# A change to a kernel

A Trainium2 kernel in raw Bass. Each change is traced through the code before it is run; then its result is given, and at the end why.

## The inputs

From the reference program:

~~~python
D_MODEL = 1024
BATCH = 1
SEQ = 1024
DEPTH = 1
DEC_BATCH = 8
DEC_SEQ = 8
PAST_LEN = 2048
PAGE_SIZE = 128
MIX_WIDTH = D_MODEL
DA_WIDTH = MIX_WIDTH // 2
DA_HEAD_DIM = 64
DA_HEADS = DA_WIDTH // (2 * DA_HEAD_DIM)
HG_WIDTH = MIX_WIDTH - DA_WIDTH
HG_EXPAND = 128
HG_HEADS = HG_WIDTH // HG_EXPAND
HG_DV = HG_WIDTH // HG_HEADS
HG_CHUNK = 64
Q_BLOCK = 128
N_GROUPS = 4
EXPERTS_PER_GROUP = 4
N_EXPERTS = N_GROUPS * EXPERTS_PER_GROUP
TOP_K_INNER = 2
EXPERT_FF = D_MODEL // 4
IN_COLS = 3 * DA_WIDTH + 4 * HG_WIDTH
EPS = 1e-6
NEG_INF = -1e30
kernel_name = "hymba_diffattn_hgrn2_hiermoe_step"
~~~

The reference program's inputs, by name, type and shape:

~~~text
x_prompt: float32 [1, 1024, 1024]
x_sample: float32 [8, 8, 1024]
cache_k: float32 [1, 160, 128, 4, 128]
cache_v: float32 [1, 160, 128, 4, 128]
state_hgrn: float32 [1, 8, 4, 128, 128]
page_table: int32 [8, 16]
norm1_w: float32 [1, 1024]
w_in: float32 [1, 1024, 3584]
q_norm_w: float32 [1, 64]
k_norm_w: float32 [1, 64]
lambda_q1: float32 [1, 64]
lambda_k1: float32 [1, 64]
lambda_q2: float32 [1, 64]
lambda_k2: float32 [1, 64]
subln_w: float32 [1, 128]
hg_lb: float32 [2, 512]
hg_norm_w: float32 [1, 128]
w_out: float32 [1, 1024, 1024]
norm2_w: float32 [1, 1024]
w_router_grp: float32 [1, 1024, 4]
b_router_grp: float32 [1, 4]
w_router_exp: float32 [1, 1024, 16]
b_router_exp: float32 [1, 16]
w_gate: float32 [1, 16, 1024, 256]
w_up: float32 [1, 16, 1024, 256]
w_down: float32 [1, 16, 256, 1024]
~~~

## The kernel

This version passes the check below. Parts that the changes do not touch are left out, as marked.

~~~python
from contextlib import ExitStack
import concourse.bass as bass
from concourse import mybir
F32 = mybir.dt.float32
I32 = mybir.dt.int32
U8 = mybir.dt.uint8
ALU = mybir.AluOpType
ACT = mybir.ActivationFunctionType
AX = mybir.AxisListType
D = 1024
KD = D // 128
SEQ = 1024
NT = SEQ // 128
DB, DS = 8, 8
NS = DB * DS
TOK = SEQ + NS
TILES = NT + 1
GROUPS = [(0, 384), (384, 384), (768, 320)]
HEADS = 4
PAGE = 128
PAGES = 16
PG = 4
# ... lines 23 to 28 stand in the diff
NEG = -1e30
LAM_INIT = 0.2
# ... lines 31 to 34 left out
class Steps:
    def __init__(self, eng, sem):
        self.eng, self.sem, self.n, self.turn, self.per = eng, sem, 0, 0, 0
    def __call__(self, ins):
        ins.then_inc(self.sem, 1)
        self.n += 1
    def wait(self):
        self.eng.wait_ge(self.sem, self.turn * self.per + self.n)
    def begin(self, turn, per):
        self.turn, self.per, self.start = turn, per, self.n
    def end(self, turns):
        assert self.n - self.start == self.per, (self.n - self.start, self.per)
        self.n = self.start + turns * self.per
        self.turn, self.per = 0, 0
def rows(t):
    return 128 if t < NT else NS
def cols(t):
    return slice(t * 128, t * 128 + rows(t))
def build(nc, a, out):
    with ExitStack() as ctx:
        m = Named()
        sb = lambda n, s, dt=F32: ctx.enter_context(nc.sbuf_tensor(n, s, dt))
        m.ident = sb("ident", [128, 128])
        m.ones = sb("ones", [128, 128])
# ... lines 59 to 62 left out
        m.n2w = sb("n2w", [128, KD])
# ... lines 64 to 69 left out
        m.lb1 = sb("lb1", [128, HEADS])
        m.mixT = sb("mixT", [128, KD, TOK])
# ... lines 72 to 77 stand in the diff
        hgrn_phase(nc, a, out, m)
# ... lines 79 to 90 stand in the diff
                                                 act_func_set_id=LN_EXP_SET, ins=[], outs=[]))
def column(v, n):
    return v.rearrange("(p o) -> p o", o=1)
def norm_phase(nc, a, m):
    with ExitStack() as ctx:
        sb, sem = scope(nc, ctx)
        xb = sb("n_xb", [128, 2, D])
        junk = sb("n_junk", [128, D])
# ... lines 99 to 106 left out
        hs = sb("n_hs", [128, HEADS])
        x_in = [sem("n_x_in0"), sem("n_x_in1")]
        w_in = sem("n_w_in")
# ... lines 110 to 112 left out
        pool_step = sem("n_pool_step")
        transposed = sem("n_transposed")
# ... lines 115 to 120 stand in the diff
                 (m.n2w[:, :], a.norm2_w[0, :].rearrange("(c p) -> p c", p=128)),
                 (m.qw[0:64, :], column(a.q_norm_w[0, :], 64)),
# ... lines 123 to 131 left out
        def _(pool):
            step = Steps(pool, pool_step)
            for t, v in ((m.ident, 0.0), (m.ones, 1.0 / 128), (m.halves, 0.0), (m.causal, 0.0), (m.eps, EPS)):
                step(pool.memset(t[:, :], v))
            step(pool.memset(m.coef[:, 0:1], 1.0))
            step(pool.memset(m.qbd[:, :, :, :], 0.0))
            step.wait()
            step(pool.affine_select(out=m.ident[:, :], in_=m.ident[:, :], compare_op=ALU.not_equal, fill=1.0,
                                    base=0, pattern=[[-1, 128]], channel_multiplier=1))
            step(pool.affine_select(out=m.causal[:, :], in_=m.causal[:, :], compare_op=ALU.is_ge, fill=NEG,
                                    base=0, pattern=[[-1, 128]], channel_multiplier=1))
            step.wait()
            step(pool.memset(m.halves[0:64, 0:64], 1.0 / 64))
            step.wait()
            step(pool.memset(m.halves[64:128, 64:128], 1.0 / 64))
            step.wait()
        POOL_ALL = 11
        @block.sync
        def _(sp):
            def load(t, u, free):
                if free is not None:
                    sp.wait_ge(xs_ready, free)
                n = 128 if not isinstance(t, int) or t < NT else NS
                src = xp[t, :, :] if n == 128 else a.x_sample.rearrange("b t d -> (b t) d")
                sp.dma_start(xb[0:n, u, :], src).then_inc(x_in[u], 16)
            load(0, 0, None)
            load(1, 1, None)
            with nc.allow_non_contiguous_dma("small weight vectors"):
                for dst, src in SMALL:
                    sp.dma_start(dst, src).then_inc(w_in, 16)
            with sp.Fori(1, NT // 2) as j:
                for u in range(2):
                    load(j * 2 + u, u, j * 2 + u - 1)
            load(NT, 0, NT - 1)
# ... lines 166 to 249 left out
def attention_phase(nc, a, out, m):
    w_in_d = a.w_in[0, :, :].rearrange("(k p) c -> p k c", p=128)
    with ExitStack() as ctx:
        sb, sem = scope(nc, ctx)
# ... lines 254 to 267 left out
        w_in = [sem(f"a_w_in{n}") for n in "qkv"]
# ... lines 269 to 276 left out
        stored = sem("a_stored")
        saved = sem("a_saved")
        scored, max_ready, exp_done = sem("a_scored"), sem("a_max_ready"), sem("a_exp_done")
        a_ready, at_done, at_ready, av_done = sem("a_a_ready"), sem("a_at_done"), sem("a_at_ready"), sem("a_av_done")
# ... lines 281 to 286 stand in the diff
        def _(sp):
            kp = out.k_prompt[0, 0, :, :, :].rearrange("(t p) h e -> h p t e", p=128)
# ... lines 289 to 291 left out
            sp.sem_inc(stored, 1)
            with sp.Fori(0, HEADS) as h:
                for n, w in enumerate((wq, wk, wv)):
                    sp.wait_ge(projected[n] if n < 2 else v8_done, h + 1)
                    sp.dma_start(w[:, :, :], w_in_d[:, :, bass.ds(h * 128 + n * 512, 128)]).then_inc(w_in[n], 16)
                sp.wait_ge(v_ready, h + 1)
                sp.dma_start(vp[h, :, :, :], v[:, 0:NT, :]).then_inc(stored, 16)
                sp.dma_start(vs[h, :, :], v[0:NS, NT, :]).then_inc(stored, 16)
                sp.wait_ge(kt_ready, h + 1)
                sp.dma_start(kp[h, :, :, :], kt[:, 0:NT, :]).then_inc(stored, 16)
                sp.dma_start(ks[h, :, :], kt[0:NS, NT, :]).then_inc(stored, 16)
# ... lines 303 to 308 stand in the diff
                for mm in range(2):
                    o = m.qbd[64 * mm:64 * mm + 64, h, :, 8 * mm:8 * mm + 8]
                    i = qT[64 * mm:64 * mm + 64, SEQ:TOK].rearrange("p (b t) -> p b t", b=DB)
                    pool.tensor_copy(o, i).then_inc(saved, 1)
                    pool.wait_ge(saved, h * 3 + mm + 1 + 1)
                pool.wait_ge(k_ready, h + 1)
                pool.tensor_copy(m.kS[:, h, :], kT[:, SEQ:TOK]).then_inc(saved, 1)
                pool.wait_ge(saved, h * 3 + 3 + 1)
        @block.tensor
        def _(pe):
# ... lines 319 to 336 left out
            with pe.Fori(0, HEADS) as h:
# ... lines 338 to 358 left out
                def score(i):
                    L = (i + 1) * 128
# ... lines 361 to 390 left out
        def _(act):
# ... lines 392 to 394 left out
            with act.Fori(0, HEADS) as h:
# ... lines 396 to 409 left out
                def exps(i):
                    L = (i + 1) * 128
# ... lines 412 to 416 left out
                for i in range(NT):
                    act.wait_ge(at_done, h * NT + i + 1 + 1)
                    L = (i + 1) * 128
# ... lines 420 to 436 left out
        def _(dve):
            step = Steps(dve, dve_step)
            dve.sem_inc(head_done, 1)
            with dve.Fori(0, HEADS) as h:
# ... lines 441 to 456 left out
                def maxes(i):
                    L = (i + 1) * 128
# ... lines 459 to 466 left out
                for i in range(NT):
                    L = (i + 1) * 128
# ... lines 469 to 484 left out
def hgrn_phase(nc, a, out, m):
# ... lines 486 to 488 left out
    ORDER = ("f", "q", "v", "g")
    FIRST = {"q": 1536, "f": 2048, "v": 2560, "g": 3072}
    with ExitStack() as ctx:
        sb, sem = scope(nc, ctx)
# ... lines 493 to 501 left out
        sg, q, g, f, kk, lf, b, eb, qe, kd, oT, so, ro = (sb(f"h_{n}", [128, TOK]) for n in (
            "sg", "q", "g", "f", "kk", "lf", "b", "eb", "qe", "kd", "oT", "so", "ro"))
        E = sb("h_E", [128, 2, TOK])
        X = sb("h_X", [128, 2, TOK])
# ... lines 506 to 509 left out
        S = sb("h_S", [128, NT + 1, 128])
# ... lines 511 to 513 left out
        w_in = {n: sem(f"h_w_in_{n}") for n in ORDER}
# ... lines 515 to 517 left out
        s_in, stored = sem("h_s_in"), sem("h_stored")
# ... lines 519 to 527 left out
            "at_zero", "o_done", "o_squared", "o_meaned", "o_read", "ro_ready", "head_done"))
# ... lines 529 to 534 stand in the diff
            c = 1 << lv
            wd = TOK if lv < SAMPLE_LEVELS else SEQ
            x = t[:, 0:wd].rearrange("p (n two c) -> p n two c", two=2, c=c)
            n = wd // (2 * c)
            return x[:, :, 0, :], x[:, :, 1, :], x[:, :, 0, c - 1:c].to_broadcast([128, n, c])
        @block.sync
        def _(sp):
            state = a.state_hgrn[0, :, :, :, :].rearrange("b h k v -> h k b v")
            new = out.hgrn_sample[0, :, :, :, :].rearrange("b h k v -> h k b v")
            sp.sem_inc(stored, 1)
            with sp.Fori(0, HEADS) as h:
                for n in ORDER:
                    sp.wait_ge(v8_done if n == "v" else projected[n], h + 1)
                    sp.dma_start(w[n][:, :, :], w_in_d[:, :, bass.ds(h * 128 + FIRST[n], 128)]).then_inc(w_in[n], 16)
                sp.wait_ge(head_done, h + 1)
                sp.dma_start(Ss[:, :, :], state[h, :, :, :]).then_inc(s_in, 16)
                sp.wait_ge(s_ready, h * 2 + 2)
                sp.dma_start(out.hgrn_prompt[0, 0, h, :, :], S[:, NT, :]).then_inc(stored, 16)
                sp.dma_start(new[h, :, :, :], Sn[:, :, :]).then_inc(stored, 16)
# ... lines 554 to 559 stand in the diff
            pool.memset(keep[:, :], 1.0).then_inc(iota_done, 1)
            pool.wait_ge(iota_done, 4)
            pool.memset(keep[:, 0:SEQ].rearrange("p (n c) -> p n c", c=128)[:, :, 0:1], 0.0).then_inc(iota_done, 1)
            pool.memset(keep[:, SEQ:TOK].rearrange("p (n c) -> p n c", c=DS)[:, :, 0:1], 0.0).then_inc(iota_done, 1)
            with pool.Fori(0, HEADS) as h:
                pool.wait_ge(o_done, h + 1)
                pool.sem_inc(gate_pool, 1)
# ... lines 567 to 572 left out
                for lv in range(LEVELS):
# ... lines 574 to 577 left out
                    ke, _, _ = halves(kk, lv)
                    _, qo, _ = halves(q, lv)
                    ee, eo, _ = halves(E[:, u, :], lv)
                    xe, xo, _ = halves(X[:, u, :], lv)
# ... lines 582 to 584 left out
        def _(pe):
# ... lines 586 to 807 left out
def decode_phase(nc, a, out, m):
    KEYS = PAGES * PAGE
    with ExitStack() as ctx:
        sb, sem = scope(nc, ctx)
        pt = sb("d_pt", [1, DB * PAGES], I32)
# ... lines 813 to 816 left out
        KT = sb("d_KT", [128, 2, HEADS, PG * PAGE])
# ... lines 818 to 852 left out
        block = ctx.enter_context(nc.Block())
# ... lines 854 to 858 left out
        def requests(eng, unit):
            unit(0, 0, None)
            with eng.Fori(0, DB // 2 - 1) as i:
# ... lines 862 to 864 left out
        @block.sync
        def _(sp):
            sp.dma_start(pt[:, :], a.page_table.rearrange("(o b) n -> o (b n)", o=1)).then_inc(pt_in, 16)
            sp.wait_ge(pt_in, 16)
# ... lines 869 to 877 stand in the diff
                        if j == 0 and g == 0 and not early:
                            sp.wait_ge(av_done, b - 1)
                            sp.sem_inc(gate, 1)
                        sp.dma_start(K[:, s, j, :], kc[page, :, :]).then_inc(k_in[s], 16)
                        sp.dma_start(V[:, u, g * PG + j, :], vc[page, :, :]).then_inc(v_in[u], 16)
                sp.dma_start(Vn[:, u, :], out.v_sample[0, b, :, :, :].rearrange("t h e -> t (h e)")).then_inc(v_in[u], 16)
            load(0, 0, True)
            load(1, 1, True)
# ... lines 886 to 889 left out
        def _(pool):
            pool.memset(pat0[:, :], 0.0).then_inc(iota_done, 1)
            pool.memset(pat1[:, :], 0.0).then_inc(iota_done, 1)
            pool.iota(pr[:, :], [[0, 1]], base=0, channel_multiplier=1).then_inc(iota_done, 1)
            pool.iota(tk[:, :], [[1, DS]], base=0, channel_multiplier=0).then_inc(iota_done, 1)
            pool.wait_ge(iota_done, 4)
            for p, base in ((pat0, 0), (pat1, -DS)):
                v = p[:, :].rearrange("p (h t) -> p h t", h=HEADS)
                pool.affine_select(out=v, in_=v, compare_op=ALU.not_equal, fill=1.0, base=base,
                                   pattern=[[-32, HEADS], [-1, DS]], channel_multiplier=1).then_inc(iota_done, 1)
        @block.tensor
        def _(pe):
            def scores(b, u, first):
                for g in range(NPG):
                    pe.wait_ge(k_in[g % 2], (b * 2 + g // 2 + 1) * PG * 16)
                    for h in range(HEADS):
# ... lines 906 to 909 left out
                        for j in range(PG):
                            ins = pe.transpose(m.ps[:, 4 + h % 2, j * 128:j * 128 + 128],
# ... lines 912 to 1032 left out
def mix_phase(nc, a, m):
    NR = NG + NE
    with ExitStack() as ctx:
        sb, sem = scope(nc, ctx)
        wo = sb("m_wo", [128, KD, D])
        wr = sb("m_wr", [128, KD, NR])
        br = sb("m_br", [128, NR])
        xb = sb("m_xb", [128, 2, D])
        hs = sb("m_hs", [128, 2, D])
        ss = sb("m_ss", [128, 2])
        LG = sb("m_LG", [128, TILES, NR])
        place = sb("m_place", [128, TILES, EG])
# ... lines 1045 to 1050 stand in the diff
        mixed, h_ready, squared, hs_ready, transposed, evacuated, routed, logits = (sem(f"m_{n}") for n in (
# ... lines 1052 to 1057 stand in the diff
        wrg = a.w_router_grp[0, :, :].rearrange("(k p) n -> p k n", p=128)
# ... lines 1059 to 1065 stand in the diff
                src = xp[t, :, :] if t < NT else a.x_sample.rearrange("b t d -> (b t) d")
                sp.dma_start(xb[0:n, u, :], src).then_inc(x_in[u], 16)
                if t == 0:
                    for n in range(2):
                        sp.dma_start(wo[:, :, n * 512:n * 512 + 512], wo_d[:, :, n * 512:n * 512 + 512]).then_inc(wo_in[n], 16)
                    with nc.allow_non_contiguous_dma("small router weights"):
                        sp.dma_start(wr[:, :, 0:NG], wrg).then_inc(wr_in, 16)
# ... lines 1073 to 1083 stand in the diff
                u, n = t % 2, rows(t)
                for b in range(2):
                    if t == 0:
                        pe.wait_ge(wo_in[b], 16)
                    if t >= 2:
                        pe.wait_ge(h_ready, 2 * (t - 2) + b + 1)
                    for k in range(KD):
                        ins = pe.matmul(m.ps[0:n, 2 * u + b, :], m.mixT[:, k, cols(t)], wo[:, k, b * 512:b * 512 + 512],
                                        start=(k == 0), stop=(k == KD - 1))
                    ins.then_inc(mixed, 1)
            def route(t):
                u, n = t % 2, rows(t)
                pe.wait_ge(hs_ready, t + 1)
                for b in range(2):
                    if t >= 1:
                        pe.wait_ge(evacuated, 2 * (t - 1) + b + 1)
                    for c in range(4):
                        k = 4 * b + c
                        ins = pe.transpose(m.ps[:, 4 + b, c * 128:c * 128 + n], hs[0:n, u, k * 128:k * 128 + 128],
                                           m.ident[0:n, 0:n])
                    ins.then_inc(transposed, 1)
# ... lines 1105 to 1108 left out
                    pe.wait_ge(logits, t - 1)
                for k in range(KD):
# ... lines 1111 to 1121 stand in the diff
            step = Steps(act, act_step)
            for t in range(TILES):
                u, n = t % 2, rows(t)
# ... lines 1125 to 1130 stand in the diff
                step.wait()
                step(act.activation(ss[0:n, u:u + 1], ss[0:n, u:u + 1], ACT.Exp, scale=-0.5))
                step.wait()
                act.activation(hs[0:n, u, :], m.Y[0:n, t, :], ACT.Copy, scale=ss[0:n, u:u + 1]).then_inc(hs_ready, 1)
# ... lines 1135 to 1137 left out
            act.activation(w2[:, :], w2[:, :], ACT.Exp).then_inc(exp2_done, 1)
        @block.vector
        def _(dve):
            step = Steps(dve, dve_step)
            def add_x(t):
                u, n = t % 2, rows(t)
                dve.wait_ge(x_in[u], (t // 2 + 1) * 16)
                for b in range(2):
# ... lines 1146 to 1152 stand in the diff
                if t + 1 < TILES:
                    add_x(t + 1)
                for b in range(2):
                    dve.wait_ge(transposed, 2 * t + b + 1)
                    i = m.ps[:, 4 + b, :].rearrange("p (c n) -> p c n", c=4)[:, :, 0:n]
                    wn = m.n2w[:, 4 * b:4 * b + 4].unsqueeze(2).to_broadcast([128, 4, n])
                    dve.tensor_tensor(m.xT[:, 4 * b:4 * b + 4, cols(t)], i, wn, ALU.mult).then_inc(evacuated, 1)
# ... lines 1160 to 1162 left out
                dve.tensor_tensor(LG[0:n, t, :], m.ps[0:n, 6 + u, 0:NR], br[0:n, :], ALU.add).then_inc(logits, 1)
            dve.wait_ge(logits, TILES)
            wide = lambda x: x[:, :].unsqueeze(2).to_broadcast([128, TILES, EG])
            def do(ins):
                step(ins)
                step.wait()
# ... lines 1169 to 1182 left out
            do(dve.tensor_tensor(t16[:, :, :, :], E4, ohg[:, :, :].unsqueeze(3).to_broadcast([128, TILES, NG, EG]), ALU.mult))
            do(dve.tensor_reduce(es[:, :, :], t16[:, :, :, :].rearrange("p t g e -> p t e g"), AX.X, ALU.add))
            first_max(oh1, es[:, :, :], v1)
            do(dve.scalar_tensor_tensor(es[:, :, :], oh1[:, :, :], -BIG, es[:, :, :], ALU.mult, ALU.add))
            first_max(oh2, es[:, :, :], v2)
            do(dve.tensor_tensor(w2[:, :], v2[:, :], v1[:, :], ALU.subtract))
            dve.sem_inc(v_diff, 1)
# ... lines 1190 to 1287 stand in the diff
_OUTS = [("y_prompt", (1, SEQ, D)), ("y_sample", (DB, DS, D)), ("k_prompt", (1, 1, SEQ, HEADS, 128)),
         ("v_prompt", (1, 1, SEQ, HEADS, 128)), ("hgrn_prompt", (1, 1, HEADS, 128, 128)),
# ... lines 1290 to 1301 left out
    for name, shape in _OUTS:
# ... lines 1303 to 1306 left out
~~~

## The check

Each version is built for the chip and then run in the instruction-level simulator with its race detector on. The run must end, and the outputs must be finite and agree with the reference within bounds. A version can fail by a data race, a semaphore race, a deadlock, NaN or inf, wrong values, a read of memory that it has not written, or a refusal by the build. The simulator fills memory that was never written with NaN and refuses most reads of bytes that still belong to an earlier tile.

## Change 1, to the kernel above

~~~diff
--- before.py
+++ after.py
@@ -23,6 +23,9 @@
 NPG = PAGES // PG
 NE, NG, EG = 16, 4, 4
 FF = 256
+TOP = 2
+SLOTS = (TOP * 1088 - NE) // 128 + NE
+RING = 3
 LEVELS = 7
 SAMPLE_LEVELS = 3
 EPS = 1e-6
@@ -72,6 +75,9 @@
         m.xT = sb("xT", [128, KD, TOK])
         m.qbd = sb("qbd", [128, HEADS, DB, 32])
         m.kS = sb("kS", [128, HEADS, NS])
+        m.hn_rows = nc.dram_tensor("hn_rows", (TOK, D), F32, kind="Internal").ap()
+        m.slot_rows = nc.dram_tensor("slot_rows", (SLOTS * 128, 1), F32, kind="Internal").ap()
+        m.expert_rows = nc.dram_tensor("expert_rows", (SLOTS * 128, D), F32, kind="Internal").ap()
         m.ps = ctx.enter_context(nc.psum_tensor("ps", [128, 8, 512], F32))
         norm_phase(nc, a, m)
         attention_phase(nc, a, out, m)
@@ -79,12 +85,24 @@
         decode_phase(nc, a, out, m)
         with ExitStack() as late:
             m.Y = late.enter_context(nc.sbuf_tensor("Y", [128, TILES, D], F32))
-            m.gates = late.enter_context(nc.sbuf_tensor("gates", [128, TILES, NE], F32))
+            sb = lambda n, s, dt=F32: late.enter_context(nc.sbuf_tensor(n, s, dt))
+            m.w1 = sb("w1", [128, TILES])
+            m.w2 = sb("w2", [128, TILES])
+            m.pos1 = sb("pos1", [128, TILES], I32)
+            m.pos2 = sb("pos2", [128, TILES], I32)
+            m.slot_tok = sb("slot_tok", [128, SLOTS], I32)
+            m.tile_expert = sb("tile_expert", [1, SLOTS], I32)
+            m.tile_ring = sb("tile_ring", [1, SLOTS], I32)
+            m.cum = sb("cum", [1, NE], I32)
             mix_phase(nc, a, m)
             moe_phase(nc, a, out, m)
 def scope(nc, ctx):
     sb = lambda n, s, dt=F32: ctx.enter_context(nc.sbuf_tensor(n, s, dt))
-    sem = lambda n: ctx.enter_context(nc.semaphore(n))
+    made = []
+    def sem(n):
+        made.append(ctx.enter_context(nc.semaphore(n)))
+        return made[-1]
+    sem.made = made
     return sb, sem
 def load_ln_exp(nc, act):
     act.add_instruction(mybir.InstLoadActFuncSet(name=nc.get_next_instruction_name(), engine=mybir.EngineType.Activation,
@@ -115,6 +133,7 @@
         evacuated = sem("n_evacuated")
         small = sem("n_small")
         small_exp = sem("n_small_exp")
+        m.old_sems = sem.made
         block = ctx.enter_context(nc.Block())
         xp = a.x_prompt[0, :, :].rearrange("(t p) d -> t p d", p=128)
         SMALL = [(m.n1w[:, :], a.norm1_w[0, :].rearrange("(c p) -> p c", p=128)),
@@ -281,6 +300,7 @@
         o_squared, o_meaned, o_read, ro_ready = (sem(n) for n in ("a_o_squared", "a_o_meaned", "a_o_read", "a_ro_ready"))
         head_done = sem("a_head_done")
         act_step, dve_step = sem("a_act_step"), sem("a_dve_step")
+        old_sems, m.old_sems = m.old_sems, sem.made
         block = ctx.enter_context(nc.Block())
         flat = m.ps[:, :, :].rearrange("p b n -> p (b n)")
         @block.sync
@@ -303,6 +323,8 @@
             sp.wait_ge(stored, 64 * HEADS + 1)
         @block.gpsimd
         def _(pool):
+            for s in old_sems:
+                pool.sem_clear(s)
             pool.sem_inc(saved, 1)
             with pool.Fori(0, HEADS) as h:
                 pool.wait_ge(q_ready, h + 1)
@@ -529,6 +551,7 @@
         gate, gate_pool = sem("h_gate"), sem("h_gate_pool")
         mixed = sem("h_mixed")
         iota_done, setup_step, dve_step = sem("h_iota_done"), sem("h_setup_step"), sem("h_dve_step")
+        old_sems, m.old_sems = m.old_sems, sem.made
         block = ctx.enter_context(nc.Block())
         flat = m.ps[:, :, :].rearrange("p b n -> p (b n)")
         def halves(t, lv):
@@ -554,6 +577,8 @@
             sp.wait_ge(stored, 32 * HEADS + 1)
         @block.gpsimd
         def _(pool):
+            for s in old_sems:
+                pool.sem_clear(s)
             pool.iota(si[:, :], [[0, 128]], base=0, channel_multiplier=1).then_inc(iota_done, 1)
             pool.iota(ti[:, :], [[1, 128]], base=0, channel_multiplier=0).then_inc(iota_done, 1)
             pool.memset(S[:, 0, :], 0.0).then_inc(iota_done, 1)
@@ -869,9 +894,10 @@
             def load(b, u, early):
                 for g in range(NPG):
                     s = g % 2
-                    for j in range(PG):
-                        page = sp.value_load(pt[0:1, bass.ds(b * PAGES + g * PG + j, 1)], min_val=0,
-                                             max_val=a.cache_k.shape[1] - 1)
+                    _, pages = nc.values_load_multi_w_load_instructions(
+                        pt[0:1, bass.ds(b * PAGES + g * PG, PG)], engines=[mybir.EngineType.SP], min_val=0,
+                        max_val=a.cache_k.shape[1] - 1)
+                    for j, page in enumerate(pages):
                         if j == 0 and (not early or b * NPG + g >= 2):
                             sp.wait_ge(k_used, b * NPG + g - 1)
                             sp.sem_inc(gate, 1)
@@ -1045,6 +1071,21 @@
         gm, gz, tm, v1, v2, w1, w2 = (sb(f"m_{n}", [128, TILES]) for n in ("gm", "gz", "tm", "v1", "v2", "w1", "w2"))
         t4, ohg, oh1, oh2, es, ge = (sb(f"m_{n}", [128, TILES, EG]) for n in ("t4", "ohg", "oh1", "oh2", "es", "ge"))
         t16 = sb("m_t16", [128, TILES, NG, EG])
+        sel1, sel2, sel, pos = (sb(f"m_{n}", [128, TILES, NE]) for n in ("sel1", "sel2", "sel", "pos"))
+        pre = sb("m_pre", [128, TILES + 1, NE])
+        before = sb("m_before", [128, 128])
+        valid = sb("m_valid", [128, TILES])
+        tokf = sb("m_tokf", [128, TILES])
+        zero = sb("m_zero", [SLOTS, 128])
+        one16 = sb("m_one16", [128, NE])
+        cnt, tl, cumf, base = (sb(f"m_{n}", [128, NE]) for n in ("cnt", "tl", "cumf", "base"))
+        cnti, tli = sb("m_cnti", [128, NE], I32), sb("m_tli", [128, NE], I32)
+        posf = sb("m_posf", [128, 2, TILES])
+        tilef = sb("m_tilef", [1, SLOTS])
+        over = sb("m_over", [1, SLOTS, NE])
+        ef = sb("m_ef", [1, SLOTS])
+        third = sb("m_third", [1, SLOTS], I32)
+        rows_t = sb("m_rows_t", [SLOTS, 128])
         wo_in = [sem("m_wo_in0"), sem("m_wo_in1")]
         wr_in = sem("m_wr_in")
         x_in = [sem("m_x_in0"), sem("m_x_in1")]
@@ -1052,6 +1093,9 @@
             "mixed", "h_ready", "squared", "hs_ready", "transposed", "evacuated", "routed", "logits"))
         act_step, dve_step, pool_step = sem("m_act_step"), sem("m_dve_step"), sem("m_pool_step")
         shifted, exp_done, v_diff, exp2_done = (sem(f"m_{n}") for n in ("shifted", "exp_done", "v_diff", "exp2_done"))
+        hn_stored = [sem("m_hn_stored0"), sem("m_hn_stored1")]
+        zeroed, scattered, rows_in = (sem(f"m_{n}") for n in ("zeroed", "scattered", "rows_in"))
+        sel_ready, counted, pos_ready, rows_done = (sem(f"m_{n}") for n in ("sel_ready", "counted", "pos_ready", "rows_done"))
         block = ctx.enter_context(nc.Block())
         wo_d = a.w_out[0, :, :].rearrange("(k p) n -> p k n", p=128)
         xp = a.x_prompt[0, :, :].rearrange("(t p) d -> t p d", p=128)
@@ -1059,7 +1103,12 @@
         wre = a.w_router_exp[0, :, :].rearrange("(k p) n -> p k n", p=128)
         @block.sync
         def _(sp):
+            def store(t):
+                sp.wait_ge(hs_ready, t + 1)
+                sp.dma_start(m.hn_rows[t * 128:t * 128 + rows(t), :], hs[0:rows(t), t % 2, :]).then_inc(hn_stored[t % 2], 16)
             for t in range(TILES):
+                if t >= 2:
+                    store(t - 2)
                 u, n = t % 2, rows(t)
                 if t >= 2:
                     sp.wait_ge(h_ready, 2 * (t - 1))
@@ -1073,11 +1122,41 @@
                         sp.dma_start(wr[:, :, NG:NR], wre).then_inc(wr_in, 16)
                         sp.dma_start(br[:, 0:NG], a.b_router_grp[0, :].partition_broadcast(128)).then_inc(wr_in, 16)
                         sp.dma_start(br[:, NG:NR], a.b_router_exp[0, :].partition_broadcast(128)).then_inc(wr_in, 16)
+            store(TILES - 2)
+            store(TILES - 1)
+            sp.wait_ge(scattered, 16 * 2 * TILES)
+            sp.dma_start(rows_t[:, :], m.slot_rows.rearrange("(i p) o -> i (p o)", p=128)).then_inc(rows_in, 16)
+            sp.wait_ge(hn_stored[0], 16 * (TILES // 2 + 1))
+            sp.wait_ge(hn_stored[1], 16 * (TILES // 2))
         @block.gpsimd
         def _(pool):
-            pool.memset(LG[:, :, :], 0.0).then_inc(pool_step, 1)
+            step = Steps(pool, pool_step)
+            def do(ins):
+                step(ins)
+                step.wait()
+            do(pool.memset(LG[:, :, :], 0.0))
             for e in range(EG):
-                pool.memset(place[:, :, e:e + 1], float(EG - e)).then_inc(pool_step, 1)
+                do(pool.memset(place[:, :, e:e + 1], float(EG - e)))
+            do(pool.memset(before[:, :], 0.0))
+            do(pool.affine_select(out=before[:, :], in_=before[:, :], compare_op=ALU.is_ge, fill=1.0,
+                                  base=0, pattern=[[-1, 128]], channel_multiplier=1))
+            do(pool.memset(valid[:, :], 1.0))
+            do(pool.memset(valid[NS:128, NT:TILES], 0.0))
+            do(pool.memset(pre[:, 0, :], 0.0))
+            do(pool.memset(one16[:, :], 1.0))
+            do(pool.memset(zero[:, :], 0.0))
+            pool.dma_start(m.slot_rows.rearrange("(i p) o -> i (p o)", p=128), zero[:, :]).then_inc(zeroed, 16)
+            do(pool.iota(tokf[:, :], [[128, TILES]], base=0, channel_multiplier=1, allow_small_or_imprecise_dtypes=True))
+            do(pool.iota(tilef[:, :], [[1, SLOTS]], base=0, channel_multiplier=0, allow_small_or_imprecise_dtypes=True))
+            pool.wait_ge(zeroed, 16)
+            pool.wait_ge(pos_ready, 1)
+            for p in (m.pos1, m.pos2):
+                for t in range(TILES):
+                    n = rows(t)
+                    pool.indirect_dma_start(m.slot_rows, bass.IndirectOffsetOnAxis(ap=p[0:n, t:t + 1], axis=0),
+                                            tokf[0:n, t:t + 1], None).then_inc(scattered, 16)
+            pool.wait_ge(scattered, 16 * 2 * TILES)
+        POOL_ALL = EG + 10
         @block.tensor
         def _(pe):
             def project(t):
@@ -1111,11 +1190,21 @@
                     ins = pe.matmul(m.ps[0:n, 6 + u, 0:NR], m.xT[:, k, cols(t)], wr[:, k, :],
                                     start=(k == 0), stop=(k == KD - 1))
                 ins.then_inc(routed, 1)
+            def count():
+                pe.wait_ge(sel_ready, 1)
+                s = sel[:, :, :].rearrange("p t e -> p (t e)")
+                pe.matmul(m.ps[:, 0, 0:TILES * NE], before[:, :], s, start=True, stop=True)
+                pe.matmul(m.ps[:, 1, 0:TILES * NE], m.ones[:, :], s, start=True, stop=True).then_inc(counted, 1)
+            def turn_rows():
+                pe.wait_ge(rows_in, 16)
+                pe.transpose(m.ps[:, 2, 0:SLOTS], rows_t[:, :], m.ident[0:SLOTS, 0:SLOTS]).then_inc(rows_done, 1)
             project(0)
             for t in range(TILES):
                 if t + 1 < TILES:
                     project(t + 1)
                 route(t)
+            count()
+            turn_rows()
         @block.scalar
         def _(act):
             load_ln_exp(nc, act)
@@ -1125,6 +1214,7 @@
                 act.wait_ge(h_ready, 2 * t + 2)
                 if t >= 2:
                     act.wait_ge(transposed, 2 * (t - 1))
+                    act.wait_ge(hn_stored[u], 16 * (t // 2))
                 step(act.activation(hs[0:n, u, :], m.Y[0:n, t, :], ACT.Square, accum_out=ss[0:n, u:u + 1]))
                 step.wait()
                 step(act.activation(ss[0:n, u:u + 1], ss[0:n, u:u + 1], ACT.Ln, scale=1.0 / D, bias=m.eps[0:n, :]))
@@ -1146,7 +1236,7 @@
                     dve.wait_ge(mixed, 2 * t + b + 1)
                     c = slice(b * 512, b * 512 + 512)
                     dve.tensor_tensor(m.Y[0:n, t, c], m.ps[0:n, 2 * u + b, :], xb[0:n, u, c], ALU.add).then_inc(h_ready, 1)
-            dve.wait_ge(pool_step, 1 + EG)
+            dve.wait_ge(pool_step, POOL_ALL)
             add_x(0)
             for t in range(TILES):
                 u, n = t % 2, rows(t)
@@ -1190,98 +1280,268 @@
             dve.wait_ge(exp2_done, 1)
             do(dve.tensor_scalar(w1[:, :], w2[:, :], 1.0, None, ALU.add))
             do(dve.reciprocal(w1[:, :], w1[:, :]))
-            do(dve.tensor_tensor(w1[:, :], w1[:, :], gz[:, :], ALU.mult))
-            do(dve.tensor_tensor(w2[:, :], w2[:, :], w1[:, :], ALU.mult))
-            do(dve.tensor_tensor(oh1[:, :, :], oh1[:, :, :], wide(w1), ALU.mult))
-            do(dve.tensor_tensor(oh2[:, :, :], oh2[:, :, :], wide(w2), ALU.mult))
-            do(dve.tensor_tensor(ge[:, :, :], oh1[:, :, :], oh2[:, :, :], ALU.add))
-            do(dve.tensor_tensor(m.gates[:, :, :].rearrange("p t (g e) -> p t g e", g=NG),
-                                 ge[:, :, :].unsqueeze(2).to_broadcast([128, TILES, NG, EG]),
-                                 ohg[:, :, :].unsqueeze(3).to_broadcast([128, TILES, NG, EG]), ALU.mult))
+            do(dve.tensor_tensor(m.w1[:, :], w1[:, :], gz[:, :], ALU.mult))
+            do(dve.tensor_tensor(m.w2[:, :], w2[:, :], m.w1[:, :], ALU.mult))
+            ohg4 = ohg[:, :, :].unsqueeze(3).to_broadcast([128, TILES, NG, EG])
+            for s, oh in ((sel1, oh1), (sel2, oh2)):
+                do(dve.tensor_tensor(s[:, :, :].rearrange("p t (g e) -> p t g e", g=NG), ohg4,
+                                     oh[:, :, :].unsqueeze(2).to_broadcast([128, TILES, NG, EG]), ALU.mult))
+            do(dve.tensor_tensor(sel[:, :, :], sel1[:, :, :], sel2[:, :, :], ALU.add))
+            do(dve.tensor_tensor(sel[:, :, :], sel[:, :, :], valid[:, :].unsqueeze(2).to_broadcast([128, TILES, NE]), ALU.mult))
+            dve.sem_inc(sel_ready, 1)
+            dve.wait_ge(counted, 1)
+            for t in range(TILES):
+                do(dve.scalar_tensor_tensor(pre[:, t + 1, :], m.ps[:, 1, t * NE:t * NE + NE], 128.0, pre[:, t, :],
+                                            ALU.mult, ALU.add))
+            do(dve.tensor_scalar(cnti[:, :], pre[:, TILES, :], 127.0, None, ALU.add))
+            do(dve.tensor_scalar(tli[:, :], cnti[:, :], 7, None, ALU.logical_shift_right))
+            do(dve.tensor_copy(tl[:, :], tli[:, :]))
+            do(dve.tensor_tensor_scan(cumf[:, :], one16[:, :], tl[:, :], 0.0, ALU.mult, ALU.add))
+            do(dve.tensor_tensor(base[:, :], cumf[:, :], tl[:, :], ALU.subtract))
+            do(dve.tensor_scalar(base[:, :], base[:, :], 128.0, None, ALU.mult))
+            do(dve.tensor_tensor(pos[:, :, :], m.ps[:, 0, 0:TILES * NE].rearrange("p (t e) -> p t e", e=NE),
+                                 pre[:, 0:TILES, :], ALU.add))
+            do(dve.tensor_tensor(pos[:, :, :], pos[:, :, :], base[:, :].unsqueeze(1).to_broadcast([128, TILES, NE]), ALU.add))
+            for n, (s, p) in enumerate(((sel1, m.pos1), (sel2, m.pos2))):
+                do(dve.tensor_tensor(s[:, :, :], s[:, :, :], pos[:, :, :], ALU.mult))
+                do(dve.tensor_reduce(posf[:, n, :], s[:, :, :], AX.X, ALU.add))
+                do(dve.tensor_copy(p[:, :], posf[:, n, :]))
+            dve.sem_inc(pos_ready, 1)
+            do(dve.tensor_copy(m.cum[:, :], cumf[0:1, :]))
+            do(dve.tensor_tensor(over[:, :, :], tilef[:, :].unsqueeze(2).to_broadcast([1, SLOTS, NE]),
+                                 cumf[0:1, :].unsqueeze(1).to_broadcast([1, SLOTS, NE]), ALU.is_ge))
+            do(dve.tensor_reduce(ef[:, :], over[:, :, :], AX.X, ALU.add))
+            do(dve.tensor_scalar(ef[:, :], ef[:, :], float(NE - 1), None, ALU.min))
+            do(dve.tensor_copy(m.tile_expert[:, :], ef[:, :]))
+            do(dve.tensor_scalar(third[:, :], ef[:, :], 11.0, None, ALU.mult))
+            do(dve.tensor_scalar(third[:, :], third[:, :], 5, None, ALU.logical_shift_right))
+            do(dve.scalar_tensor_tensor(m.tile_ring[:, :], third[:, :], -3.0, ef[:, :], ALU.mult, ALU.add))
+            dve.wait_ge(rows_done, 1)
+            do(dve.tensor_copy(m.slot_tok[:, :], m.ps[:, 2, 0:SLOTS]))
 def moe_phase(nc, a, out, m):
     FC = FF // 128
+    EW = KD * 2 * FF
     with ExitStack() as ctx:
         sb, sem = scope(nc, ctx)
-        wg = sb("e_wg", [128, 2, KD, FF])
-        wu = sb("e_wu", [128, 2, KD, FF])
-        wd = sb("e_wd", [128, 2, FC, D])
-        sg = sb("e_sg", [128, 512])
-        hT = sb("e_hT", [128, FC, TOK])
-        w_in = [sem("e_w_in0"), sem("e_w_in1")]
-        up_done, silu_done, h_ready, down_done, added, stored = (sem(f"e_{n}") for n in (
-            "up_done", "silu_done", "h_ready", "down_done", "added", "stored"))
+        ring = sb("e_ring", [128, RING * (EW + FC * D)])
+        up_w = ring[:, 0:RING * EW].rearrange("p (r k f) -> p r k f", r=RING, k=KD)
+        down_w = ring[:, RING * EW:].rearrange("p (r f n) -> p (r f) n", r=RING, f=FC)
+        up_k = ring[:, 0:RING * EW].rearrange("p (r f) -> p r f", f=2 * FF)
+        spare = m.xT[:, :, :].rearrange("p k t -> p (k t)")
+        xg = spare[:, 0:2 * D].rearrange("p (u d) -> p u d", u=2)
+        xgT = spare[:, 2 * D:4 * D].rearrange("p (u k n) -> p u k n", u=2, k=KD)
+        oE = spare[:, 4 * D:6 * D].rearrange("p (u d) -> p u d", u=2)
+        hid = sb("e_hid", [128, 2, FF])
+        sg = sb("e_sg", [128, 2, FF])
+        hT = sb("e_hT", [128, 2, FF])
+        idx = sb("e_idx", [128, 2], I32)
+        back = m.mixT[:, :, :].rearrange("p k t -> p (k t)")[:, 0:8 * D].rearrange("p (s j d) -> p s j d", s=4, j=TOP)
+        w_in = [sem(f"e_w_in{r}") for r in range(RING)]
+        w_ready, tile_done = sem("e_w_ready"), sem("e_tile_done")
+        idx_ready, x_in, x_turned, xt_ready = sem("e_idx_ready"), [sem("e_x_in0"), sem("e_x_in1")], sem("e_x_turned"), sem("e_xt_ready")
+        up_done, silu_done, hid_ready, h_turned, ht_ready = (sem(f"e_{n}") for n in (
+            "up_done", "silu_done", "hid_ready", "h_turned", "ht_ready"))
+        down_done, o_left, o_right = sem("e_down_done"), sem("e_o_left"), sem("e_o_right")
+        o_stored = [sem("e_o_stored0"), sem("e_o_stored1")]
+        back_in = [sem(f"e_back_in{s}") for s in range(4)]
+        act_gate, pool_gate = sem("e_act_gate"), sem("e_pool_gate")
+        added1, added, y_stored = sem("e_added1"), sem("e_added"), sem("e_y_stored")
         block = ctx.enter_context(nc.Block())
         wg_d = a.w_gate[0, :, :, :].rearrange("e (k p) f -> e p k f", p=128)
         wu_d = a.w_up[0, :, :, :].rearrange("e (k p) f -> e p k f", p=128)
         wd_d = a.w_down[0, :, :, :].rearrange("e (k p) n -> e p k n", p=128)
-        NU = FC * len(GROUPS)
+        orow = m.expert_rows.rearrange("(i p) d -> i p d", p=128)
         @block.sync
         def _(sp):
-            def load(e, u):
-                sp.dma_start(wg[:, u, :, :], wg_d[e, :, :, :]).then_inc(w_in[u], 16)
-                sp.dma_start(wu[:, u, :, :], wu_d[e, :, :, :]).then_inc(w_in[u], 16)
-                sp.dma_start(wd[:, u, :, :], wd_d[e, :, :, :]).then_inc(w_in[u], 16)
-            load(0, 0)
-            load(1, 1)
-            with sp.Fori(1, NE // 2) as i:
+            def load(e, r):
+                sp.dma_start(up_w[:, r, :, 0:FF], wg_d[e, :, :, :]).then_inc(w_in[r], 16)
+                sp.dma_start(up_w[:, r, :, FF:2 * FF], wu_d[e, :, :, :]).then_inc(w_in[r], 16)
+                sp.dma_start(down_w[:, FC * r:FC * r + FC, :], wd_d[e, :, :, :]).then_inc(w_in[r], 16)
+            def landed(r, turn):
+                sp.wait_ge(w_in[r], turn * 48 + 48)
+                sp.sem_inc(w_ready, 1)
+            def replace(e, r, turn):
+                tiles = sp.value_load(m.cum[0:1, bass.ds(e - RING, 1)], min_val=0, max_val=SLOTS)
+                sp.wait_ge(tile_done, tiles + 1)
+                load(e, r)
+                landed((r - 1) % RING, turn if r else turn - 1)
+            for r in range(RING):
+                load(r, r)
+            landed(0, 0)
+            landed(1, 0)
+            with sp.Fori(1, NE // RING) as j:
+                for r in range(RING):
+                    replace(j * RING + r, r, j)
+            replace(NE - 1, 0, NE // RING)
+            landed(0, NE // RING)
+        @block.gpsimd
+        def _(pool):
+            def gather(i, u, turn):
+                if turn is not None:
+                    pool.wait_ge(x_in[u], turn * 16)
+                    pool.wait_ge(x_turned, i - 1)
+                pool.tensor_copy(idx[:, u:u + 1], m.slot_tok[:, bass.ds(i, 1)]).then_inc(idx_ready, 1)
+                pool.wait_ge(idx_ready, i + 1)
+                pool.sem_inc(pool_gate, 1)
+                pool.indirect_dma_start(xg[:, u, :], None, m.hn_rows,
+                                        bass.IndirectOffsetOnAxis(ap=idx[:, u:u + 1], axis=0)).then_inc(x_in[u], 16)
+            gather(0, 0, None)
+            gather(1, 1, None)
+            with pool.Fori(1, SLOTS // 2) as j:
                 for u in range(2):
-                    sp.wait_ge(down_done, (i * 2 + u - 1) * TILES * 2)
-                    load(i * 2 + u, u)
-            sp.wait_ge(added, NE * TILES * 2 + 4)
-            sp.dma_start(out.y_prompt[0, :, :].rearrange("(t p) d -> p t d", p=128), m.Y[:, 0:NT, :]).then_inc(stored, 16)
-            sp.dma_start(out.y_sample.rearrange("b t d -> (b t) d"), m.Y[0:NS, NT, :]).then_inc(stored, 16)
-            sp.wait_ge(stored, 32)
+                    gather(j * 2 + u, u, j)
+            for u in range(2):
+                pool.wait_ge(o_stored[u], SLOTS // 2 * 16)
+            for t in range(TILES):
+                n, s = rows(t), t % 4
+                if t >= 4:
+                    pool.wait_ge(added, t - 3)
+                for j, p in enumerate((m.pos1, m.pos2)):
+                    pool.indirect_dma_start(back[0:n, s, j, :], None, m.expert_rows,
+                                            bass.IndirectOffsetOnAxis(ap=p[0:n, t:t + 1], axis=0)).then_inc(back_in[s], 16)
         @block.tensor
         def _(pe):
-            with pe.Fori(0, NE // 2) as i:
-                for u in range(2):
-                    e = i * 2 + u
-                    pe.wait_ge(w_in[u], i * 48 + 48)
-                    for n in range(NU):
-                        f, (c0, w0) = n // 3, GROUPS[n % 3]
-                        pe.wait_ge(h_ready, e * NU + n + 1)
-                        for w, b in ((wg, 2 * (n % 2)), (wu, 2 * (n % 2) + 1)):
-                            for k in range(KD):
-                                ins = pe.matmul(m.ps[:, b, 0:w0], w[:, u, k, f * 128:f * 128 + 128],
-                                                m.xT[:, k, c0:c0 + w0], start=(k == 0), stop=(k == KD - 1))
-                            ins.then_inc(up_done, 1)
-                    pe.wait_ge(h_ready, e * NU + NU + 2)
-                    for t in range(TILES):
-                        for b in range(2):
-                            pe.wait_ge(added, e * 2 * TILES + (2 * t + b + 1 if t else 4))
-                            for f in range(FC):
-                                ins = pe.matmul(m.ps[0:rows(t), 4 + 2 * (t % 2) + b, :], hT[:, f, cols(t)],
-                                                wd[:, u, f, b * 512:b * 512 + 512], start=(f == 0), stop=(f == FC - 1))
-                            ins.then_inc(down_done, 1)
+            def turn_x(i, u, turn):
+                pe.wait_ge(x_in[u], turn * 16 + 16)
+                if not (isinstance(i, int) and i == 0):
+                    pe.wait_ge(xt_ready, i)
+                for k in range(KD):
+                    ins = pe.transpose(m.ps[:, k // 4, k % 4 * 128:k % 4 * 128 + 128],
+                                       xg[:, u, k * 128:k * 128 + 128], m.ident[:, :])
+                ins.then_inc(x_turned, 1)
+            def expert_of(i):
+                e = pe.value_load(m.tile_expert[0:1, bass.ds(i, 1)], min_val=0, max_val=NE - 1)
+                r = pe.value_load(m.tile_ring[0:1, bass.ds(i, 1)], min_val=0, max_val=RING - 1)
+                return e, r
+            def up(i, u):
+                e, r = expert_of(i)
+                pe.wait_ge(xt_ready, i + 1)
+                pe.wait_ge(w_ready, e + 1)
+                for k in range(KD):
+                    ins = pe.matmul(m.ps[:, 2 + u, :], xgT[:, u, k, :], up_k[:, bass.ds(r * KD + k, 1), :].squeeze(1),
+                                    start=(k == 0), stop=(k == KD - 1))
+                ins.then_inc(up_done, 1)
+            def down(i, u):
+                r = pe.value_load(m.tile_ring[0:1, bass.ds(i, 1)], min_val=0, max_val=RING - 1)
+                pe.wait_ge(hid_ready, i + 1)
+                for f in range(FC):
+                    ins = pe.transpose(m.ps[:, 4 + u, f * 128:f * 128 + 128], hid[:, u, f * 128:f * 128 + 128], m.ident[:, :])
+                ins.then_inc(h_turned, 1)
+                pe.wait_ge(ht_ready, i + 1)
+                if not (isinstance(i, int) and i == 0):
+                    pe.wait_ge(o_left, i)
+                    pe.wait_ge(o_right, i)
+                for b in range(2):
+                    for f in range(FC):
+                        ins = pe.matmul(m.ps[:, 6 + b, :], hT[:, u, f * 128:f * 128 + 128],
+                                        down_w[:, bass.ds(r * FC + f, 1), b * 512:b * 512 + 512].squeeze(1),
+                                        start=(f == 0), stop=(f == FC - 1))
+                    ins.then_inc(down_done, 1)
+                pe.sem_inc(tile_done, 1)
+            pe.sem_inc(tile_done, 1)
+            turn_x(0, 0, 0)
+            turn_x(1, 1, 0)
+            up(0, 0)
+            up(1, 1)
+            turn_x(2, 0, 1)
+            down(0, 0)
+            with pe.Fori(1, SLOTS // 2 - 1) as j:
+                turn_x(j * 2 + 1, 1, j)
+                up(j * 2, 0)
+                down(j * 2 - 1, 1)
+                turn_x(j * 2 + 2, 0, j + 1)
+                up(j * 2 + 1, 1)
+                down(j * 2, 0)
+            turn_x(SLOTS - 1, 1, SLOTS // 2 - 1)
+            up(SLOTS - 2, 0)
+            down(SLOTS - 3, 1)
+            up(SLOTS - 1, 1)
+            down(SLOTS - 2, 0)
+            down(SLOTS - 1, 1)
         @block.scalar
         def _(act):
-            with act.Fori(0, NE // 2) as i:
-                for u in range(2):
-                    e = i * 2 + u
-                    for n in range(NU):
-                        w0 = GROUPS[n % 3][1]
-                        act.wait_ge(up_done, e * 2 * NU + 2 * n + 1)
-                        act.wait_ge(h_ready, e * NU + n + 2)
-                        act.activation(sg[:, 0:w0], m.ps[:, 2 * (n % 2), 0:w0], ACT.Silu).then_inc(silu_done, 1)
+            def silu(i, u):
+                act.wait_ge(up_done, i + 1)
+                act.activation(sg[:, u, :], m.ps[:, 2 + u, 0:FF], ACT.Silu).then_inc(silu_done, 1)
+            def rest(i, u, turn):
+                act.wait_ge(h_turned, i + 1)
+                act.activation(hT[:, u, :], m.ps[:, 4 + u, 0:FF], ACT.Copy).then_inc(ht_ready, 1)
+                act.wait_ge(down_done, 2 * i + 1)
+                if not (isinstance(turn, int) and turn == 0):
+                    act.wait_ge(o_stored[u], turn * 16)
+                act.activation(oE[:, u, 0:512], m.ps[:, 6, :], ACT.Copy).then_inc(o_left, 1)
+                act.wait_ge(o_left, i + 1)
+                act.wait_ge(o_right, i + 1)
+                act.sem_inc(act_gate, 1)
+                act.dma_start(orow[i, :, :], oE[:, u, :]).then_inc(o_stored[u], 16)
+            silu(0, 0)
+            silu(1, 1)
+            rest(0, 0, 0)
+            silu(2, 0)
+            rest(1, 1, 0)
+            silu(3, 1)
+            rest(2, 0, 1)
+            with act.Fori(2, SLOTS // 2) as j:
+                silu(j * 2, 0)
+                rest(j * 2 - 1, 1, j - 1)
+                silu(j * 2 + 1, 1)
+                rest(j * 2, 0, j)
+            rest(SLOTS - 1, 1, SLOTS // 2 - 1)
+            for t in range(TILES):
+                act.wait_ge(added, t + 1)
+                dst = out.y_prompt[0, t * 128:t * 128 + 128, :] if t < NT else out.y_sample.rearrange("b t d -> (b t) d")
+                act.dma_start(dst, m.Y[0:rows(t), t, :]).then_inc(y_stored, 16)
+            act.wait_ge(y_stored, 16 * TILES)
         @block.vector
         def _(dve):
-            dve.sem_inc(h_ready, 2)
-            dve.sem_inc(added, 4)
-            with dve.Fori(0, NE // 2) as i:
-                for u in range(2):
-                    e = i * 2 + u
-                    for n in range(NU):
-                        f, (c0, w0) = n // 3, GROUPS[n % 3]
-                        dve.wait_ge(silu_done, e * NU + n + 1)
-                        dve.wait_ge(up_done, e * 2 * NU + 2 * n + 2)
-                        dve.tensor_tensor(hT[:, f, c0:c0 + w0], sg[:, 0:w0], m.ps[:, 2 * (n % 2) + 1, 0:w0],
-                                          ALU.mult).then_inc(h_ready, 1)
-                    for t in range(TILES):
-                        for b in range(2):
-                            dve.wait_ge(down_done, e * 2 * TILES + 2 * t + b + 1)
-                            y = m.Y[0:rows(t), t, b * 512:b * 512 + 512]
-                            dve.scalar_tensor_tensor(y, m.ps[0:rows(t), 4 + 2 * (t % 2) + b, :],
-                                                     m.gates[0:rows(t), t, bass.ds(e, 1)], y, ALU.mult, ALU.add).then_inc(added, 1)
+            def turn(i, u):
+                for b in range(2):
+                    if b == 0:
+                        dve.wait_ge(x_turned, i + 1)
+                    p = m.ps[:, b, :].rearrange("p (c n) -> p c n", c=4)
+                    wn = m.n2w[:, 4 * b:4 * b + 4].unsqueeze(2).to_broadcast([128, 4, 128])
+                    ins = dve.tensor_tensor(xgT[:, u, 4 * b:4 * b + 4, :], p, wn, ALU.mult)
+                ins.then_inc(xt_ready, 1)
+            def hidden(i, u):
+                dve.wait_ge(silu_done, i + 1)
+                dve.tensor_tensor(hid[:, u, :], sg[:, u, :], m.ps[:, 2 + u, FF:2 * FF], ALU.mult).then_inc(hid_ready, 1)
+            def right(i, u, turn_):
+                dve.wait_ge(down_done, 2 * i + 2)
+                if not (isinstance(turn_, int) and turn_ == 0):
+                    dve.wait_ge(o_stored[u], turn_ * 16)
+                dve.tensor_copy(oE[:, u, 512:1024], m.ps[:, 7, :]).then_inc(o_right, 1)
+            turn(0, 0)
+            turn(1, 1)
+            hidden(0, 0)
+            hidden(1, 1)
+            turn(2, 0)
+            right(0, 0, 0)
+            turn(3, 1)
+            hidden(2, 0)
+            right(1, 1, 0)
+            turn(4, 0)
+            hidden(3, 1)
+            right(2, 0, 1)
+            with dve.Fori(2, SLOTS // 2 - 1) as j:
+                turn(j * 2 + 1, 1)
+                hidden(j * 2, 0)
+                right(j * 2 - 1, 1, j - 1)
+                turn(j * 2 + 2, 0)
+                hidden(j * 2 + 1, 1)
+                right(j * 2, 0, j)
+            turn(SLOTS - 1, 1)
+            hidden(SLOTS - 2, 0)
+            right(SLOTS - 3, 1, SLOTS // 2 - 2)
+            hidden(SLOTS - 1, 1)
+            right(SLOTS - 2, 0, SLOTS // 2 - 1)
+            right(SLOTS - 1, 1, SLOTS // 2 - 1)
+            for t in range(TILES):
+                n, s = rows(t), t % 4
+                dve.wait_ge(back_in[s], (t // 4 + 1) * 32)
+                y = m.Y[0:n, t, :]
+                dve.scalar_tensor_tensor(y, back[0:n, s, 0, :], m.w1[0:n, t:t + 1], y, ALU.mult, ALU.add).then_inc(added1, 1)
+                dve.wait_ge(added1, t + 1)
+                dve.scalar_tensor_tensor(y, back[0:n, s, 1, :], m.w2[0:n, t:t + 1], y, ALU.mult, ALU.add).then_inc(added, 1)
 _INS = ["x_prompt", "x_sample", "cache_k", "cache_v", "state_hgrn", "page_table", "norm1_w", "w_in", "q_norm_w",
         "k_norm_w", "lambda_q1", "lambda_k1", "lambda_q2", "lambda_k2", "subln_w", "hg_lb", "hg_norm_w", "w_out",
         "norm2_w", "w_router_grp", "b_router_grp", "w_router_exp", "b_router_exp", "w_gate", "w_up", "w_down"]
~~~

### Trace

1. Hunks, in order.
- Constants: `SLOTS` = 2160 // 128 + 16 = 32, `RING` = 3.
- Three DRAM tensors; `m.gates` replaced by `w1`, `w2`, `pos1`, `pos2`, `slot_tok`, `tile_expert`, `tile_ring`, `cum`.
- `sem.made` lists semaphores; Pool clears the norm list in attention and the attention list in hgrn.
- Decode: four page numbers per load.
- Mix: `hs` stored to `hn_rows` (`hn_stored`); Pool set-up and scatter; `count` on banks 0, 1; `turn_rows` on bank 2; DVE slot arithmetic.
- MoE: weight `ring`, `xg`/`xgT`/`oE` over `xT`, `back` over `mixT`, banks 0 to 7, a pipeline of 32 tiles.

2. The clears. Could `pool.sem_clear(s)` hit a live semaphore? The handles come from a closed phase and are cleared after the new phase has allocated its own. Whether released numbers are handed out again is builder behaviour; the Trainium skill does not say. Left open. The same holds for `values_load_multi_w_load_instructions` and `pe.value_load`; the decode index range stays within 0..127.

3. `POOL_ALL`. The `do` calls: `LG` 1, `place` 4, `before` 2, `valid` 2, `pre`, `one16`, `zero`, two iotas: 14 = EG + 10. The scatter follows `zeroed` 16 and `pos_ready`; 18 DMAs give 288, the value SP waits for.

4. `hs` stores. ACT rewrites `hs[u]` at t = 2 after `hn_stored[0]` 16, at t = 8 after 64. A cycle through SP? `store(t - 2)` needs `hs_ready` t − 1, which needs only loads up to t − 2 and `store(t - 4)`, all issued earlier. Final waits 80 and 64 match five and four stores. `store(t)` waits `hs_ready` t + 1, which follows ACT's wait, so one store is in flight per semaphore.

5. Slot arithmetic. `before[p, j]` is filled with 1 where p < j, an exclusive count; `ones` = 1/128 is undone by 128.0. Rows 64..127 of tile 8 have `LG` = 0 and are masked by `valid`. Tiles needed are at most (2176 + 16·127) // 128 = 32, so slots stay below 4096. `third`: 2·11>>5 = 0, 3·11>>5 = 1, 14·11>>5 = 4, 15·11>>5 = 5, equal to e // 3. Banks 0, 1, 2 were last read by `add_x`; PE waited `hs_ready` 9, downstream of `h_ready` 18. Unused slots hold token 0 from `zero`, a written row.

6. Gather. `gather(2, 0, 1)` waits `x_in[0]` 16 (frees `idx`) and `x_turned` 1 (frees `xg[0]`); `gather(31, 1, 15)` waits 240 and 30. PE waits `turn * 16 + 16`, up to 256. Views need 6144 and 8192 of 8704 elements. `ring` is 73,728 bytes; `Y`, `xT`, `mixT` add 106,496, well under the limit.

7. PSUM and staging reuse. `turn_x(i)` waits `xt_ready` i for banks 0, 1. `up(2)` follows `down(0)`, which waited `hid_ready` 1; `up(31)` follows `down(29)`: bank 2+u and `sg[u]` are free. `xgT[u]` is rewritten after `x_turned` i + 1, attached to a transpose behind `up(i - 2)`; the Trainium skill, "TensorE: Matmul & The Clock Gate", states that matmuls end in program order. Banks 6, 7 wait `o_left` i, `o_right` i; `oE[u]` waits `o_stored[u]`. ACT and DVE share bank 2+u only across `silu_done`.

8. Progress. Prologue: PE turns 0, 1, up 0, 1, turn 2, down 0; DVE turn 0, 1, hidden 0, 1, turn 2, right 0; ACT silu 0, 1, rest 0. Each wait is met by an earlier item. Loops end at PE `down(28)`, DVE `right(28)`, ACT `rest(30)`, and the tails finish tile 31. `o_stored` reach 256 each. `back[s]` is reused after `added` t − 3.

9. Weight counts. `w_in[0]` gets experts 0, 3, …, 15: 288 = 5·48 + 48. `replace(3, 0, 1)` lands slot 2, turn 0; `replace(15, 0, 5)` lands slot 2, turn 4 (240). Can `up(i)` starve? For expert e it needs `w_ready` e + 1, given inside `replace(e + 1)` after `tile_done` ≥ cum[e − 2] + 1. At `up(i)` `tile_done` is i. With i = cum[e − 1], this holds when expert e − 1 owns a tile. An empty expert would hang; 2176 picks over 16 experts average 136, so this is only possible.

10. Slot release. SP runs `sp.wait_ge(tile_done, tiles + 1)` and then `load(e, r)`, whose third DMA writes `down_w[:, FC * r:FC * r + FC, :]`. The readers are the four matmuls of `down`, through `down_w[:, bass.ds(r * FC + f, 1), ...]`. Their attached increment is `down_done`; the release is the separate line `pe.sem_inc(tile_done, 1)`. Does that line prove the matmuls have finished? The Trainium skill, "PSUM — Partial Sum Buffer", says a semaphore operation runs on the sequencer, which only waits for earlier instructions to be dispatched, so a trailing increment can fire while a matmul is in flight. No `pe.wait_ge(down_done, ...)` stands before it.

11. With numbers. Take cum[0] = 2. `replace(3, 0, 1)` waits `tile_done` 3: one initial increment, `down(0)`, `down(1)`. Before the third increment PE had waited `hid_ready` 2, `ht_ready` 2, `o_left` 1, `o_right` 1. These cover `up(1)`, so the `up_w` half is released soundly, and they cover the down matmuls of tile 0 only. Tile 1's matmuls read `down_w` rows 0 and 1, and expert 3's DMA writes the same rows. SP waits neither on `down_done` nor on `o_left`/`o_right`; its earlier `w_in` waits concern loads. With cum[0] = 1 the same holds for tile 0. It recurs for each of the 13 `replace` calls whose expert e − 3 owns a tile. The new `sem_inc` lines on `sel_ready`, `pos_ready` and `w_ready` each follow a wait on the producer's completion.

12. Weighing. The counts, slot arithmetic and bank reuse close. The missing order of step 11 holds on every schedule and is met at the first `replace`, early in the MoE phase. The empty-expert hang is data dependent and unlikely; the clears and builder calls of step 2 come earlier but rest on unknown behaviour. The forecast is a data race on `ring`: SP's load of expert 3 into `down_w` slot 0 against the last down matmuls of expert 0.

Verdict before the run: it fails with a data race (chance of passing: 22 in 100).

### Result

The version failed with a data race.

~~~text
RaceCondition: Single-core race (core 0)
WRITE(e_ring) without proper synchronization with prior op READ(e_ring) which is PE instruction #3749, but this WRITE is only synchronized with PE instructions through #3748. The current op is SDMA packets on HWDGE queue of SP (qSPDynamicHW) engines 0,1,2,3,4,5,6,7,8,9,10,11,12,13,14,15 (#379 on engine 0).
Prior Instruction I-6124 :  PE Matmult out=[dt.float32@ps_set+3072:[[4096, 128], [1, 512]]] in=[dt.float32@e_ring_set:R[PE_tmp_6122][[18432, 128], [1, 512]], dt.float32@e_hT_set+256:[[512, 128], [1, 128]]] start_tensor_calc=True stop_tensor_calc=False tile_size=(128, 128) tile_position=(0, 0) 
Current Instruction I-5492 :  SP DMACopy out=[dt.float32@e_ring_set+12288:[[18432, 128], [1024, 2], [1, 1024]], R64[SP_bcreg0_lo:SP_bcreg0_hi]] in=[dt.float32@in_w_down_set:R[SP_tmp_5488][[1024, 128], [131072, 2], [1, 1024]], R64[SP_bcreg0_lo:SP_bcreg0_hi]] queue=qSPDynamicHW mode=Copy oob_is_err=True cce_op=AluOpType.bypass single_packet=False ant_dge_precooked=True  update:S[e_w_in0]+=16
~~~

## Trying a fix

Steps 10 and 11 found this: I-5492, SP's write at `e_ring_set+12288`, is the third load into `down_w` slot 0. I-6124, PE's read #3749 with bank 6 output and `e_hT_set+256`, is an odd tile's first down matmul. The release `pe.sem_inc(tile_done, 1)` covers PE only through #3748. It must follow `down_done` 2i + 2.

~~~diff
--- before.py
+++ after.py
@@ -1438,4 +1438,5 @@
                                         start=(f == 0), stop=(f == FC - 1))
                     ins.then_inc(down_done, 1)
+                pe.wait_ge(down_done, 2 * i + 2)
                 pe.sem_inc(tile_done, 1)
             pe.sem_inc(tile_done, 1)
~~~

Each tile adds two to `down_done`, so 2i + 2 proves all four down matmuls finished before SP may reload the slot; the up matmuls come earlier on PE. The wait needs only PE's own issued work, so it closes no cycle, and later `down_done` increments are ordered after it. What remains is the hang over an empty expert, and the later weight turns and final gathers, which the race kept from running. These look sound on paper. Chance of passing: 77 in 100.

The patched version passed the check.

The pass confirms that the release needed the matmuls' completion; the patched version was not run on a chip. The patch cures the fault with more order than needed: `pe.wait_ge(down_done, 2 * i + 2)` also holds PE's later transposes and up matmuls behind each tile's down matmuls, an overlap given up. SP waiting on `down_done` at `2 * tiles` would hold only the loads; that was not run. Nothing else of the change is lost. One wording of the try needs mending: I-5492 is the third DMA of one `load` into slot 0, the one that fills `down_w`, not a third filling of that slot; the message does not give the expert.

## Why change 1 failed

The rule is in the Trainium skill, "PSUM — Partial Sum Buffer": an increment executed by the sequencer waits only for dispatch of earlier instructions; one attached to the matmul signals completion. Before the change SP waited on `down_done`, attached to the last reader, before it loaded a slot again. A chip is exposed too, since nothing holds the DMA behind the matmuls; how often it would overtake them is not run.

The trace in hindsight. Steps 10 and 11 decided it; the example cum[0] = 2, tile 1, fits the odd tile in the message, and the 13 `replace` calls recount as 4·3 + 1. One slip, step 9: "At `up(i)` `tile_done` is i" fails at i = 0, where the initial increment makes it 1; the argument is unaffected. Step 2 rested on unknown builder behaviour; the patched version keeps the clears and register loads, so the simulator accepts them, which settles nothing about the chip. Step 9's average of 136 picks is exact; that no expert is empty was a guess about the data. Its "An empty expert would hang" is too wide: a lone empty expert hangs only among experts 1 to 13, since expert 1 gets its `w_ready` count before any `replace` and expert 15 waits only for `tile_done` cum[12] + 1. The patched version keeps that empty-expert hang; these inputs do not meet it, and no inputs that would meet it are run.

To carry over. When a change uses `pe.sem_inc` to free a buffer that PE's matmuls read, check that something proves the last reader complete: the increment is attached to that reader or to a later matmul behind it on PE, or sits on or behind a drain, or follows a wait that only the reader's completion can meet. A bare `pe.sem_inc` after matmuls covers only what PE had already waited for or drained.
